# A change to a kernel

A Trainium2 kernel in raw Bass. Each change is traced through the code before it is run; then its result is given, and at the end why.

## The inputs

From the reference program:

~~~python
D_MODEL = 1024
BATCH = 1
SEQ = 256
DEPTH = 2
D_MIX = D_MODEL
RET_HEADS = 4
RET_HEAD_DIM = 128
RET_WIDTH = RET_HEADS * RET_HEAD_DIM
RET_CHUNK = 128
GDN_HEADS = 4
GDN_HEAD_DIM = 128
GDN_WIDTH = GDN_HEADS * GDN_HEAD_DIM
GDN_CHUNK = 64
CONV_K = 5
D_FF = 2816
MEM_LEN = 256
XATTN_HEADS = 4
XATTN_HEAD_DIM = D_MODEL // XATTN_HEADS
ROPE_BASE = 10000.0
NORM_EPS = 1e-6
N_SUBLAYERS = 4
IN_COLS = 4 * RET_WIDTH + 4 * GDN_WIDTH + 4 * GDN_HEADS
IN_SPLITS = (RET_WIDTH, 2 * RET_WIDTH, 3 * RET_WIDTH, 4 * RET_WIDTH,
             4 * RET_WIDTH + 3 * GDN_WIDTH, 4 * RET_WIDTH + 4 * GDN_WIDTH,
             4 * RET_WIDTH + 4 * GDN_WIDTH + 2 * GDN_HEADS)
DEPTH_2 = 1
SSM_EXPAND = 2
SSM_D_INNER = SSM_EXPAND * D_MODEL
SSM_HEAD_DIM = 64
SSM_N_HEADS = SSM_D_INNER // SSM_HEAD_DIM
SSM_N_GROUPS = 4
SSM_D_STATE = 128
SSM_CONV = 4
SSM_CHUNK = 128
SSM_CONV_DIM = SSM_D_INNER + 2 * SSM_N_GROUPS * SSM_D_STATE
ATT_HEAD_DIM = 128
ATT_HEADS_PER_GROUP = 4
def setup_inputs(seed=0):
    out = dict(first_inputs(seed))
    for name, value in second_inputs(seed + 1).items():
        if name != "x":
            out[name + "_2"] = value
    return out
def setup_inputs(seed=0):
    import zlib
    import numpy as np
    out = dict(_drawn_inputs(seed))
    spreads = {}
    factors = {'gdn_norm': 3.676,
     'norm_mix_2': 3.123,
     'b_gate_2': 22.393,
     'conv_b_2': 8.0,
     'd_skip_2': 30.528,
     'ssm_norm_2': 5.119,
     'norm_ffn_2': 3.335}
    for name, (base, spread) in spreads.items():
        noise = np.random.default_rng([zlib.crc32(name.encode()), seed]).standard_normal(out[name].shape)
        drawn = base * np.exp(spread * noise) if base else spread * noise
        out[name] = __import__('jax').numpy.asarray(drawn.astype(out[name].dtype))
    for name, factor in factors.items():
        out[name] = (out[name] * factor).astype(out[name].dtype)
    return out
~~~

## The kernel

This version passes the check below. Parts that the changes do not touch are left out, as marked.

~~~python
from contextlib import ExitStack
import numpy as np
import concourse.bass as bass
from concourse import mybir
F32 = mybir.dt.float32
F32R = mybir.dt.float32r
I32 = mybir.dt.int32
AF = mybir.ActivationFunctionType
ALU = mybir.AluOpType
AX = mybir.AxisListType.X
P = 128
SEQ = 256
NT = SEQ // P
D = 1024
KT = D // P
# ... lines 16 to 19 left out
EPS = 1e-6
UNIT = 2048
RING = 3
LAYER_UNITS = 102
FFN_UNITS = 3 * CH
# ... lines 25 to 29 left out
TWO_PI = 2.0 * np.pi
C_IDENT, C_ONES, C_UI, C_LI = 0, 128, 256, 384
C_REL = 512
C_INV = 1024
C_LEN = 1032
# ... lines 35 to 65 left out
    half = np.arange(64, dtype=np.float32)
    inv = (np.float32(10000.0) ** (-half / np.float32(64))).astype(np.float32)
    ang = (np.arange(SEQ, dtype=np.float32)[None, :] * inv[:, None]).astype(np.float64)
# ... lines 69 to 74 left out
    def count(self, name, k=1):
        self.n[name] = self.n.get(name, 0) + k
        return self.value(name, self.n[name])
    def skip(self, name, k=1):
        self.n[name] = self.n.get(name, 0) + k
    def value(self, name, value):
        return value if self.i is None else self.i * self.per[name] + value
# ... lines 82 to 87 left out
        self.before = dict(self.p.n)
# ... lines 89 to 102 left out
def build(nc, a, out, stop=99, dump=None):
    ctx = ExitStack()
    with ctx:
        def sb(name, shape, dt=F32):
            return ctx.enter_context(nc.sbuf_tensor(name, shape, dt))
        sems = {}
# ... lines 109 to 112 left out
        sems = Sems()
        raw = [sb(f"raw{i}", [P, UNIT]) for i in range(RING)]
# ... lines 115 to 117 left out
        uT = [sb("uT_hi", [P, KT, SEQ], F32R), sb("uT_lo", [P, KT, SEQ], F32R)]
        mT = [sb("memT_hi", [P, KT, SEQ], F32R), sb("memT_lo", [P, KT, SEQ], F32R)]
        hT = [sb("hT_hi", [P, 4, SEQ], F32R), sb("hT_lo", [P, 4, SEQ], F32R)]
        rows = sb("rows", [P, 3, D])
        cst = sb("cst", [P, C_LEN])
        lvl = sb("lvl", [P, 7 * P], mybir.dt.bfloat16)
        msk4 = sb("msk4", [P, 4, P], mybir.dt.bfloat16)
        small = sb("small", [P, 488])
        st = sb("st", [P, 64])
        A = 15616
        arena = sb("arena", [P, A])
        bank = [ctx.enter_context(nc.psum_tensor(f"bank{i}", [P, 512], F32)) for i in range(8)]
        ident = cst[:, C_IDENT:C_IDENT + P]
        ones = cst[:, C_ONES:C_ONES + P]
        UI = cst[:, C_UI:C_UI + P]
        LI = cst[:, C_LI:C_LI + P]
        def view(off, *dims):
            n = int(np.prod(dims))
            v = arena[:, off:off + n]
            if len(dims) == 2:
                return v.rearrange("p (a b) -> p a b", a=dims[0])
            if len(dims) == 3:
                return v.rearrange("p (a b c) -> p a b c", a=dims[0], b=dims[1])
# ... lines 141 to 146 stand in the diff
        memx = view(11312, NT, D)
        cin = view(0, 12, 260)
        sq = view(0, 8, 256)
# ... lines 150 to 170 left out
        cosT = sb("cosT", [P, SEQ])
        sinT = sb("sinT", [P, SEQ])
# ... lines 173 to 187 left out
        ysb = view(13568, NT, D)
# ... lines 189 to 198 left out
        Z_DT, Z_AL, Z_DS, Z_CW, Z_CB, Z_BG, Z_WD = 0, 32, 64, 96, 192, 216, 232
# ... lines 200 to 205 left out
        @block.sync
# ... lines 207 to 217 stand in the diff
                    sp.dma_start(raw[s][:], a["w"][i * RING + (RING + s)]).then_inc(sems[f"raw_landed{s}"], 16)
            sp.wait_ge(sems["out_ready"], 1)
            sp.dma_start(out[0].rearrange("(t p) d -> p t d", p=P), x[:]).then_inc(sems["stored"], 16)
            sp.wait_ge(sems["stored"], 16)
        @block.gpsimd
        def _(pool):
# ... lines 224 to 230 left out
        def _(act):
            p = Prog(act)
            state = {"split": 0, "row": 0}
            def fn(o, i, f, **k):
                return act.activation(o, i, f, **k)
# ... lines 236 to 243 left out
                        act.wait_ge(sems["unit_done"], p.value("unit_done", n - RING + 1))
# ... lines 245 to 248 left out
            def row():
                r = state["row"]
                if r < N_ROWS:
# ... lines 252 to 270 stand in the diff
                for n, b in enumerate(banks):
# ... lines 272 to 286 stand in the diff
                    fn(sg[q], bank[4 + 2 * q][:, :], AF.Silu).then_inc(sems["silu_gate"], 1)
                    split()
                    act.wait_ge(sems["ff_product"], p.count("ff_product"))
                    fn(hT[0][:, 2 * q:2 * q + 2, :], hb[q].rearrange("p (a b) -> p a b", a=2), AF.Copy)\
# ... lines 291 to 303 stand in the diff
                       "ff_product": 2}
                s0 = state["split"]
                with p.loop((CH - 5) // 2, per):
                    chunk(3, u0 + 8)
                    chunk(4, u0 + 11)
                state["split"] = s0 + 6 * ((CH - 5) // 2)
# ... lines 310 to 348 stand in the diff
                m0 = base + FFN_UNITS
                split_to(m0)
                act.wait_ge(sems["conv_pad"], p.count("conv_pad"))
                for j in range(6):
                    act.wait_ge(sems["unit_done"], p.value("unit_done", m0 + j + 1))
                    fn(cin[:, 2 * j:2 * j + 2, 2:258], bank[j][:, :].rearrange("p (a b) -> p a b", a=2), AF.Copy)\
                        .then_inc(sems["conv_in"], 1)
# ... lines 356 to 359 left out
                    act.wait_ge(sems["unit_done"], p.value("unit_done", u + 1))
# ... lines 361 to 370 left out
                    act.wait_ge(sems["unit_done"], p.value("unit_done", u + 1))
# ... lines 372 to 387 left out
                for g in range(3):
# ... lines 389 to 391 left out
                    if g < 2:
                        fn(sq[:, 4 * g:4 * g + 4, :], cout[:, 4 * g:4 * g + 4, :], AF.Square).then_inc(sems["squares"], 1)
                    else:
                        fn(st[:, 50:51], cout[:, 8, 0:1], AF.Copy).then_inc(sems["v_ready"], 1)
# ... lines 396 to 409 stand in the diff
                for j in range(4):
                    u = m0 + 16 + j
                    split_to(u)
                    act.wait_ge(sems["unit_done"], p.value("unit_done", u + 1))
# ... lines 414 to 419 left out
                for pair in range(2):
# ... lines 421 to 427 left out
                    for l in range(1, 7):
                        for s in range(2):
                            act.wait_ge(sems[f"act_bank{4 * s}"], p.count(f"act_bank{4 * s}"))
                            fn(G[s][0], bank[4 * s][:, :].rearrange("p (a b) -> p a b", a=4), AF.Copy)\
                                .then_inc(sems[f"act_read{4 * s}"], 1)
                    for s in range(2):
                        act.wait_ge(sems[f"act_bank{4 * s + 1}"], p.count(f"act_bank{4 * s + 1}"))
# ... lines 435 to 441 stand in the diff
                    act.wait_ge(sems["unit_done"], p.value("unit_done", u + 1))
                    fn(vx[:, :, j * 256:(j + 1) * 256], bank[j][:, :].rearrange("p (a b) -> p a b", a=2), AF.Copy)\
                        .then_inc(sems[f"act_read{j}"], 1)
# ... lines 445 to 455 stand in the diff
                for j in range(4):
                    u = m0 + 28 + j
                    split_to(u)
                    act.wait_ge(sems["unit_done"], p.value("unit_done", u + 1))
# ... lines 460 to 462 left out
                for h in range(HEADS):
                    act.wait_ge(sems["xmax"], p.count("xmax"))
                    for t in range(NT):
                        r = fn(px[h % 2][:, t, :], bank[4 + h % 2][:, t * 256:(t + 1) * 256], AF.Exp, scale=1.0 / 16,
                               bias=st[:, 2 * h + t + 12:2 * h + t + 13], accum_out=st[:, 2 * h + t + 20:2 * h + t + 21])
                    r.then_inc(sems["xexp"], 1)
                    act.wait_ge(sems[f"act_bank{6 + h % 2}"], p.count(f"act_bank{6 + h % 2}"))
                    fn(pxT[h % 2], bank[6 + h % 2][:, :].rearrange("p (a b) -> p a b", a=2), AF.Copy)\
                        .then_inc(sems[f"act_read{6 + h % 2}"], 1)
                    act.wait_ge(sems[f"act_bank{h % 2}"], p.count(f"act_bank{h % 2}"))
                    fn(uT[0][:, 2 * h:2 * h + 2, :], bank[h % 2][:, :].rearrange("p (a b) -> p a b", a=2), AF.Copy)\
# ... lines 474 to 483 stand in the diff
                row()
                last = ffn(base + 69)
# ... lines 486 to 492 stand in the diff
                return bank[b][:, :].rearrange("p (a b) -> p a b", a=2)
# ... lines 494 to 500 stand in the diff
            row()
# ... lines 502 to 509 left out
            for g in range(SSM_GROUPS):
# ... lines 511 to 513 left out
                    act.wait_ge(sems["unit_done"], p.value("unit_done", u + j + 1))
                    fn(cin2[:, 2 * j:2 * j + 2, 3:259], half2(2 + j), AF.Copy).then_inc(sems["conv_in"], 1)
                for j in range(2):
                    split_to(u + 3 + j)
                    act.wait_ge(sems["unit_done"], p.value("unit_done", u + 4 + j))
# ... lines 519 to 534 left out
                for hp in range(4):
                    act.wait_ge(sems["ssm_arg"], p.count("ssm_arg"))
                    fn(Eb[hp % 2], Eb[hp % 2], AF.Exp).then_inc(sems["ssm_decay"], 1)
# ... lines 538 to 544 stand in the diff
                for j in range(9):
                    g, kind = j // 3, j % 3
                    split_to(u + j)
                    act.wait_ge(sems["unit_done"], p.value("unit_done", u + j + 1))
# ... lines 549 to 559 left out
                for hh in range(2):
                    o = 48 * hh
                    gf = gat[:, :, :].rearrange("p a b -> p (a b)")
                    for g in range(3):
                        act.wait_ge(sems["att_max"], p.count("att_max"))
                        for t in range(NT):
                            c = o + 2 * g + t
                            r = fn(Pb[hh][:, g, t, :], Pb[hh][:, g, t, :], AF.Exp, bias=gf[:, c:c + 1],
                                   accum_out=gf[:, c + 6:c + 7])
# ... lines 569 to 578 left out
            for j in range(8):
                u = b2 + 38 + j
                split_to(u)
                act.wait_ge(sems["unit_done"], p.value("unit_done", u + 1))
                for q in range(2):
                    i = 2 * j + q
                    r = fn(gates[:, i, :], bank[j][:, q * SEQ:(q + 1) * SEQ], AF.Sigmoid,
                           bias=small[:, Z_BG + i:Z_BG + i + 1])
# ... lines 587 to 591 left out
            act.wait_ge(sems["mixed"], p.count("mixed"))
# ... lines 593 to 599 stand in the diff
            last = ffn(b2 + 60)
# ... lines 601 to 607 stand in the diff
            state = {"row": 0}
            tt, ts, stt = dve.tensor_tensor, dve.tensor_scalar, dve.scalar_tensor_tensor
# ... lines 610 to 613 left out
                return rows[:, r % 3, :]
# ... lines 615 to 621 stand in the diff
                    dve.wait_ge(sems["hi_part"], p.count("hi_part"))
# ... lines 623 to 640 stand in the diff
                    dve.wait_ge(sems["unit_done"], p.value("unit_done", g + 2))
                    tt(hb[q], sg[q], bank[5 + 2 * q][:, :], ALU.mult).then_inc(sems["ff_product"], 1)
                    dve.drain()
                    dve.wait_ge(sems["h_hi"], p.count("h_hi"))
# ... lines 645 to 650 stand in the diff
                    chunk(3, u0 + 8)
# ... lines 652 to 692 stand in the diff
# ... lines 693 to 696 left out
                m0 = base + FFN_UNITS
# ... lines 698 to 712 left out
                        dve.wait_ge(sems["conv_in"], p.count("conv_in"))
# ... lines 714 to 728 left out
                dve.tensor_copy(gat[:, :, 16:24], ab[:, :, 8:16]).then_inc(sems["dve_read0"], 1)
# ... lines 730 to 755 left out
                for t in range(NT):
# ... lines 757 to 770 left out
                    dve.tensor_reduce(st[:, 12 + 4 * t:16 + 4 * t], sqt, AX, ALU.add).then_inc(sems["ret_sq"], 1)
                for t in range(NT):
# ... lines 773 to 779 stand in the diff
# ... lines 780 to 789 left out
                tt(gat[:, :, 40:48], bc[:, :, 8:16], gat[:, :, 24:32], ALU.subtract).then_inc(sems["dve_read0"], 1)
# ... lines 791 to 889 left out
# ... lines 890 to 903 stand in the diff
                prenorm(x)
                lo_parts(uT, (4, 5, 6, 7))
                for h in range(HEADS):
# ... lines 907 to 916 left out
                    for t in range(NT):
                        r = ts(px[h % 2][:, t, :], px[h % 2][:, t, :], den[:, t:t + 1], None, ALU.mult)
                    r.then_inc(sems["xprob"], 1)
# ... lines 920 to 932 stand in the diff
# ... lines 933 to 944 left out
                .then_inc(sems["dve_read0"], 1)
# ... lines 946 to 961 left out
            for g in range(SSM_GROUPS):
                dve.wait_ge(sems["conv_in"], p.count("conv_in", 3))
# ... lines 964 to 979 left out
                dve.tensor_copy(btok, bank[0][:, 256:384]).then_inc(sems["dve_read0"], 1)
# ... lines 981 to 1020 left out
                for c in range(2):
                    tt(ysb[:, c, yc], ytmp[:, c, :], zg[:, c, :], ALU.mult).then_inc(sems["y_raw"], 1)
# ... lines 1023 to 1029 stand in the diff
            gf = gat[:, :, :].rearrange("p a b -> p (a b)")
# ... lines 1031 to 1086 left out
                dve.wait_ge(sems["unit_done"], p.value("unit_done", b2 + 46 + 2 * c + 2))
# ... lines 1088 to 1092 left out
                dve.wait_ge(sems["unit_done"], p.value("unit_done", b2 + 54 + n // 2 + 1))
# ... lines 1094 to 1098 left out
            for n in range(4):
                dve.wait_ge(sems["hi_part"], p.count("hi_part"))
                if n == 0:
                    dve.drain()
# ... lines 1103 to 1110 stand in the diff
                        r.then_inc(sems[("bank_added", "x_ready")[h]], 1)
            add_banks(b2 + 59)
            prenorm(x)
            lo_parts(uT, (4, 5, 6, 7))
# ... lines 1115 to 1121 stand in the diff
        def _(pe):
            p = Prog(pe)
            state = {"unit": 0}
            last_reader = {}
            def acquire(b, reader):
                if reader is None:
                    return
                if b in last_reader:
                    pe.wait_ge(sems[last_reader[b]], p.count(last_reader[b]))
                last_reader[b] = f"{reader}_read{b}" if reader in ("act", "dve") else reader
# ... lines 1132 to 1135 left out
            def unit():
                s = state["unit"] % RING
# ... lines 1138 to 1148 stand in the diff
                r.then_inc(sems["unit_done"], 1)
            def proj_tok(b, reader, src):
# ... lines 1151 to 1158 left out
                r.then_inc(sems["unit_done"], 1)
            def proj_rows(src, k0, first, last):
                w = unit()
                for t in range(NT):
                    for h in range(2):
                        if first:
                            acquire(2 * t + h, "dve")
                        for k in range(2):
                            c = slice(k * D + h * 512, k * D + (h + 1) * 512)
# ... lines 1168 to 1196 stand in the diff
                gate_up(0)
                down(1)
                for b in range(4, 8):
                    del last_reader[b]
                with p.loop((CH - 3) // 2, {"w_lo": 6, "h_lo": 2}):
                    for q in range(2):
                        proj_T(6 - 2 * q, None, src)
                        proj_T(7 - 2 * q, None, src)
                        down(q)
                state["unit"] += 6 * ((CH - 3) // 2 - 1)
                down(0, last=True)
# ... lines 1208 to 1222 stand in the diff
                    proj_tok(b, "tok_out", uT)
# ... lines 1224 to 1390 left out
                        r.then_inc(sems[f"dve_bank{4 * s}"], 1)
# ... lines 1392 to 1406 stand in the diff
                def xscores(h):
# ... lines 1408 to 1438 left out
                for j in range(4):
                    proj_rows(uT, 2 * j, j == 0, j == 3)
# ... lines 1441 to 1447 stand in the diff
            transposes(ub, (4, 5, 6, 7), "u_ready")
# ... lines 1449 to 1458 left out
            for g in range(SSM_GROUPS):
# ... lines 1460 to 1470 left out
                pe.wait_ge(sems["conv_in"], p.count("conv_in", 3))
                pe.wait_ge(sems["tok_out"], p.count("tok_out", 2))
# ... lines 1473 to 1479 stand in the diff
                    ck = slice(c * P, (c + 1) * P)
# ... lines 1481 to 1520 left out
            for pr in range(2):
# ... lines 1522 to 1541 left out
                for hh in range(2):
# ... lines 1543 to 1559 left out
                    r.then_inc(sems[f"act_bank{3 * hh}"], 1)
            for j in range(8):
                proj_T(j, "gates_out", uT)
# ... lines 1563 to 1569 stand in the diff
                    w = unit()
                    for q in range(2):
# ... lines 1572 to 1574 left out
                        src = (mT, uT)[half]
# ... lines 1576 to 1579 left out
                    r.then_inc(sems["unit_done"], 1)
# ... lines 1581 to 1590 left out
                r.then_inc(sems["unit_done"], 1)
            pe.wait_ge(sems["mixed_lo"], p.count("mixed_lo", 4))
            for j in range(4):
                proj_rows(uT, 2 * j, j == 0, j == 3)
# ... lines 1595 to 1601 stand in the diff
    f = {k: np.asarray(t) for k, t in v.items()}
# ... lines 1603 to 1615 left out
    def ffn(g, u, d):
        cols(g[:, 0:256])
        cols(u[:, 0:256])
        for c in range(1, CH):
            cols(g[:, c * 256:(c + 1) * 256])
            cols(u[:, c * 256:(c + 1) * 256])
            rws(d[(c - 1) * 256:c * 256])
        rws(d[(CH - 1) * 256:])
# ... lines 1624 to 1700 left out
~~~

## The check

Each version is built for the chip and then run in the instruction-level simulator with its race detector on. The run must end, and the outputs must be finite and agree with the reference within bounds. A version can fail by a data race, a semaphore race, a deadlock, NaN or inf, wrong values, a read of memory that it has not written, or a refusal by the build. The simulator fills memory that was never written with NaN and refuses most reads of bytes that still belong to an earlier tile.

## Change 1, to the kernel above

~~~diff
--- before.py
+++ after.py
@@ -141,6 +141,9 @@
             return v
         sg = [view(0 + 512 * i, 512) for i in range(2)]
         hb = [view(1024 + 512 * i, 512) for i in range(2)]
+        posi = view(13360, 256).bitcast(I32)
+        turns, angle = view(13616, 256), view(13872, 256)
+        lvl_f32 = view(14128, 7 * P)
         ub = view(6192, NT, D)
         tmpn = view(8240, NT, D)
         junk = view(10288, D)
@@ -207,11 +210,12 @@
         def _(sp):
             p = Prog(sp)
             sp.dma_start(x[:], a["x"]).then_inc(sems["x_in"], 16)
+            sp.dma_start(raw[0][:], a["w"][0]).then_inc(sems["raw_landed0"], 16)
             sp.dma_start(cst[:], a["cst"]).then_inc(sems["cst_in"], 16)
-            sp.dma_start(view(0, 256).bitcast(I32), a["pos"].to_broadcast((P, SEQ))).then_inc(sems["pos_in"], 16)
-            sp.dma_start(view(2048, 7 * P), a["lvl"]).then_inc(sems["lvl_in"], 16)
-            for s in range(RING):
+            for s in range(1, RING):
                 sp.dma_start(raw[s][:], a["w"][s]).then_inc(sems[f"raw_landed{s}"], 16)
+            sp.dma_start(posi, a["pos"].to_broadcast((P, SEQ))).then_inc(sems["pos_in"], 16)
+            sp.dma_start(lvl_f32, a["lvl"]).then_inc(sems["lvl_in"], 16)
             with p.loop(n_units // RING - 1, {"w_lo": RING}) as i:
                 for s in range(RING):
                     sp.wait_ge(sems["w_lo"], p.count("w_lo"))
@@ -252,19 +256,15 @@
                     act.dma_start(rows[:, r % 3, :], a["rows"][r:r + 1, :].to_broadcast((P, D)))\
                         .then_inc(sems[f"row_landed{r % 3}"], 16)
                 state["row"] += 1
-            def rstd_cols(o, i, n):
+            def root(o, i, n, eps=None):
                 act.drain()
-                fn(o, i, AF.Ln, scale=1.0 / n, bias=EPS_AP(i))
-                act.drain()
-                return fn(o, o, AF.Exp, scale=-0.5)
-            def EPS_AP(i):
-                return st[:, 60:61]
-            def prenorm(src, ready, u_last):
+                return fn(o, i, AF.Sqrt, scale=1.0 / n, bias=st[:, 60:61] if eps is None else eps)
+            def prenorm(src, ready):
                 for t in range(NT):
                     if ready:
                         act.wait_ge(sems[ready], p.count(ready))
                     fn(junk[:, :], src[:, t, :], AF.Square, accum_out=st[:, t:t + 1])
-                    rstd_cols(st[:, t:t + 1], st[:, t:t + 1], D).then_inc(sems["rstd"], 1)
+                    root(st[:, t:t + 1], st[:, t:t + 1], D).then_inc(sems["rms"], 1)
             def hi_parts(dst, banks, u_last=None, k0=0):
                 if u_last is not None:
                     act.wait_ge(sems["unit_done"], p.value("unit_done", u_last + 1))
@@ -272,15 +272,21 @@
                     act.wait_ge(sems[f"act_bank{b}"], p.count(f"act_bank{b}"))
                     fn(dst[0][:, k0 + 2 * n:k0 + 2 * n + 2, :], bank[b][:, :].rearrange("p (a b) -> p a b", a=2), AF.Copy)\
                         .then_inc(sems["hi_part"], 1)
-            def postnorm(u_last):
-                act.wait_ge(sems["unit_done"], p.value("unit_done", u_last + 1))
+            def postnorm(u_last, half):
+                fn(st[:, 62:63], st[:, 60:61], AF.Sqrt)
                 for t in range(NT):
+                    if t == 0:
+                        act.wait_ge(sems["first_rows"], p.count("first_rows"))
+                    else:
+                        act.wait_ge(sems["unit_done"], p.value("unit_done", u_last + 1))
                     for h in range(2):
-                        fn(junk[:, h * 512:(h + 1) * 512], bank[2 * t + h][:, :], AF.Square, accum_out=st[:, 4 + h:5 + h])
+                        fn(junk[:, h * 512:(h + 1) * 512], bank[2 * t + h][:, :], AF.Square,
+                           accum_out=st[:, 4 + 2 * t + h:5 + 2 * t + h]).then_inc(sems["squared"], 1)
                     act.drain()
-                    fn(st[:, 2 + t:3 + t], st[:, 4:5], AF.Identity, bias=st[:, 5:6])
-                    rstd_cols(st[:, 2 + t:3 + t], st[:, 2 + t:3 + t], D).then_inc(sems["rstd"], 1)
-            def ffn(u0):
+                    fn(st[:, 2 + t:3 + t], st[:, 4 + 2 * t:5 + 2 * t], AF.Identity, bias=st[:, 5 + 2 * t:6 + 2 * t])
+                    root(st[:, 2 + t:3 + t], st[:, 2 + t:3 + t], D * half * half,
+                         st[:, 60:61] if half == 1.0 else st[:, 61:62]).then_inc(sems["rms"], 1)
+            def ffn(u0, between=None):
                 def chunk(c, g):
                     q = c % 2
                     act.wait_ge(sems["unit_done"], p.value("unit_done", g + 1))
@@ -291,13 +297,14 @@
                         .then_inc(sems["h_hi"], 1)
                     split(2)
                 split_to(u0)
-                chunk_first = u0
                 act.wait_ge(sems["unit_done"], p.value("unit_done", u0 + 1))
                 fn(sg[0], bank[4][:, :], AF.Silu).then_inc(sems["silu_gate"], 1)
                 split()
                 act.wait_ge(sems["ff_product"], p.count("ff_product"))
                 fn(hT[0][:, 0:2, :], hb[0].rearrange("p (a b) -> p a b", a=2), AF.Copy).then_inc(sems["h_hi"], 1)
                 split()
+                if between:
+                    between()
                 chunk(1, u0 + 2)
                 chunk(2, u0 + 5)
                 per = {"unit_done": 6, "raw_landed0": 32, "raw_landed1": 32, "raw_landed2": 32,
@@ -310,39 +317,41 @@
                 chunk(CH - 2, u0 + 3 * (CH - 2) - 1)
                 chunk(CH - 1, u0 + 3 * (CH - 1) - 1)
                 return u0 + 32
+            for _ in range(2):
+                row()
+            act.dma_start(memx, a["mem"]).then_inc(sems["mem_in"], 16)
             act.dma_start(small[:, 0:S_LEN], a["small"][0]).then_inc(sems["small_in"], 16)
-            act.dma_start(memx, a["mem"]).then_inc(sems["mem_in"], 16)
-            for _ in range(3):
-                row()
+            row()
             act.wait_ge(sems["eps_set"], p.count("eps_set"))
             act.wait_ge(sems["x_in"], 16)
-            act.wait_ge(sems["angle"], p.count("angle"))
-            fn(cosT[:, :], view(1024, 256), AF.Sin, scale=0.5)
-            fn(sinT[:, :], view(1024, 256), AF.Sin)
-            act.drain()
-            fn(cosT[:, :], cosT[:, :], AF.Square)
-            act.drain()
-            fn(cosT[:, :], cosT[:, :], AF.Copy, scale=-2.0, bias=1.0).then_inc(sems["trig"], 1)
+            def memory_norm():
+                act.wait_ge(sems["mem_in"], p.count("mem_in", 16))
+                prenorm(memx, None)
+                hi_parts(mT, (0, 1, 2, 3))
+                row()
             for L in range(DEPTH):
                 base = L * LAYER_UNITS
-                prenorm(x, "x_ready" if L else None, None)
+                prenorm(x, "x_ready" if L else None)
                 split_to(base)
                 hi_parts(uT, (4, 5, 6, 7))
                 row()
                 if L:
                     row()
-                if L:
                     act.dma_start(memx, a["mem"]).then_inc(sems["mem_in"], 16)
-                act.wait_ge(sems["mem_in"], p.count("mem_in", 16))
-                prenorm(memx, None, None)
-                hi_parts(mT, (0, 1, 2, 3))
-                row()
-                last = ffn(base)
+                last = ffn(base, memory_norm)
+                if L == 0:
+                    act.wait_ge(sems["angle"], p.count("angle"))
+                    fn(cosT[:, :], angle, AF.Sin, scale=0.5)
+                    fn(sinT[:, :], angle, AF.Sin)
+                    act.drain()
+                    fn(cosT[:, :], cosT[:, :], AF.Square)
+                    act.drain()
+                    fn(cosT[:, :], cosT[:, :], AF.Copy, scale=-2.0, bias=1.0).then_inc(sems["trig"], 1)
                 split_to(last)
-                postnorm(last)
+                postnorm(last, 0.5)
                 if stop == 0:
                     return
-                prenorm(x, "x_ready", None)
+                prenorm(x, "x_ready")
                 hi_parts(uT, (4, 5, 6, 7))
                 row()
                 row()
@@ -396,14 +405,15 @@
                 for j in range(4):
                     b = 4 + j
                     act.wait_ge(sems[f"act_bank{b}"], p.count(f"act_bank{b}"))
+                    fn(sq[:, 2 * j:2 * j + 2, :], bank[b][:, :].rearrange("p (a b) -> p a b", a=2), AF.Ln, bias=st[:, 60:61])\
+                        .then_inc(sems[f"act_read{b}"], 1)
+                act.drain()
+                for j in range(4):
                     o = sq[:, 2 * j:2 * j + 2, :]
-                    fn(o, bank[b][:, :].rearrange("p (a b) -> p a b", a=2), AF.Ln, bias=st[:, 60:61])\
-                        .then_inc(sems[f"act_read{b}"], 1)
-                    act.drain()
                     fn(o, o, AF.Exp, scale=-0.5).then_inc(sems["l2_scale"], 1)
                 for t in range(NT):
                     act.wait_ge(sems["ret_sq"], p.count("ret_sq"))
-                    rstd_cols(st[:, 12 + 4 * t:16 + 4 * t], st[:, 12 + 4 * t:16 + 4 * t], P).then_inc(sems["ret_rstd"], 1)
+                    root(st[:, 12 + 4 * t:16 + 4 * t], st[:, 12 + 4 * t:16 + 4 * t], P).then_inc(sems["ret_rms"], 1)
                 for j in range(4):
                     act.wait_ge(sems[f"act_bank{j}"], p.count(f"act_bank{j}"))
                     fn((ktok if j < 2 else vtok)[:, j % 2, :], bank[j][:, :], AF.Copy).then_inc(sems[f"act_read{j}"], 1)
@@ -435,7 +445,7 @@
                         fn(G[s][2][:, 0:2, :], bank[4 * s + 1][:, 0:256].rearrange("p (a b) -> p a b", a=2), AF.Copy)\
                             .then_inc(sems[f"act_read{4 * s + 1}"], 1)
                 act.wait_ge(sems["gdn_sq"], p.count("gdn_sq"))
-                rstd_cols(st[:, 20:28], st[:, 20:28], P).then_inc(sems["gdn_rstd"], 1)
+                root(st[:, 20:28], st[:, 20:28], P).then_inc(sems["gdn_rms"], 1)
                 for j in range(4):
                     u = m0 + 20 + j
                     split_to(u)
@@ -445,11 +455,11 @@
                 hi_parts(uT, (4, 5, 6, 7))
                 last = m0 + 27
                 split_to(last)
-                postnorm(last)
+                postnorm(last, 1.0)
                 if stop == 1:
                     split(n_units - state["split"])
                     return
-                prenorm(x, "x_ready", None)
+                prenorm(x, "x_ready")
                 hi_parts(uT, (4, 5, 6, 7))
                 row()
                 row()
@@ -474,10 +484,10 @@
                         .then_inc(sems["hi_part"], 1)
                 last = m0 + 35
                 split_to(last)
-                postnorm(last)
+                postnorm(last, 1.0)
                 if stop == 2:
                     return
-                prenorm(x, "x_ready", None)
+                prenorm(x, "x_ready")
                 split_to(base + 69)
                 hi_parts(uT, (4, 5, 6, 7))
                 row()
@@ -486,7 +496,7 @@
                 if L == 0:
                     act.dma_start(small[:, 0:S_LEN], a["small"][1]).then_inc(sems["small_in"], 16)
                 split_to(last)
-                postnorm(last)
+                postnorm(last, 0.5)
                 if stop == 3:
                     return
             def half2(b):
@@ -494,7 +504,7 @@
             act.dma_start(small[:, 0:Z_LEN], a["small2"]).then_inc(sems["small_in"], 16)
             act.dma_start(cosT[:, :], a["rope"][:, 0:SEQ]).then_inc(sems["rope_in"], 16)
             act.dma_start(sinT[:, :], a["rope"][:, SEQ:2 * SEQ]).then_inc(sems["rope_in"], 16)
-            prenorm(x, "x_ready", None)
+            prenorm(x, "x_ready")
             split_to(b2)
             hi_parts(uT, (4, 5, 6, 7))
             row()
@@ -538,7 +548,7 @@
                 for t in range(NT):
                     act.wait_ge(sems["y_raw"], p.count("y_raw"))
                     fn(junk2, ysb[:, t, (g % 2) * 512:(g % 2 + 1) * 512], AF.Square, accum_out=st[:, 10 + t:11 + t])
-                    rstd_cols(st[:, 10 + t:11 + t], st[:, 10 + t:11 + t], 512).then_inc(sems["y_rstd"], 1)
+                    root(st[:, 10 + t:11 + t], st[:, 10 + t:11 + t], 512).then_inc(sems["y_rms"], 1)
             for pr in range(2):
                 u = b2 + 20 + 9 * pr
                 rot = 0
@@ -593,7 +603,7 @@
             for n in range(4):
                 fn(uT[0][:, 2 * n:2 * n + 2, :], mixed[:, 2 * n:2 * n + 2, :], AF.Copy).then_inc(sems["hi_part"], 1)
             split_to(b2 + 59)
-            prenorm(x, "x_ready", None)
+            prenorm(x, "x_ready")
             split_to(b2 + 60)
             hi_parts(uT, (4, 5, 6, 7))
             row()
@@ -601,7 +611,7 @@
             for t in range(NT):
                 act.wait_ge(sems["x_ready"], p.count("x_ready"))
                 fn(junk[:, :], x[:, t, :], AF.Square, accum_out=st[:, t:t + 1])
-                rstd_cols(st[:, t:t + 1], st[:, t:t + 1], D).then_inc(sems["rstd"], 1)
+                root(st[:, t:t + 1], st[:, t:t + 1], D).then_inc(sems["rms"], 1)
         @block.vector
         def _(dve):
             p = Prog(dve)
@@ -615,7 +625,9 @@
             def prenorm(src):
                 w = use_row()
                 for t in range(NT):
-                    dve.wait_ge(sems["rstd"], p.count("rstd"))
+                    dve.wait_ge(sems["rms"], p.count("rms"))
+                    dve.reciprocal(st[:, t:t + 1], st[:, t:t + 1])
+                    dve.drain()
                     stt(ub[:, t, :], src[:, t, :], st[:, t:t + 1], w, ALU.mult, ALU.mult).then_inc(sems["u_ready"], 1)
             def lo_parts(dst, banks):
                 for n, b in enumerate(banks):
@@ -623,18 +635,19 @@
                     k = slice(2 * n, 2 * n + 2)
                     tt(dst[1][:, k, :], bank[b][:, :].rearrange("p (a b) -> p a b", a=2), dst[0][:, k, :].bitcast(F32),
                        ALU.subtract).then_inc(sems[f"dve_read{b}"], 1)
-            def postnorm(u_last, half):
+            def postnorm():
                 w = use_row()
-                dve.wait_ge(sems["unit_done"], p.value("unit_done", u_last + 1))
                 for t in range(NT):
-                    dve.wait_ge(sems["rstd"], p.count("rstd"))
                     for h in range(2):
                         c = slice(h * 512, (h + 1) * 512)
-                        stt(tmpn[:, t, c], bank[2 * t + h][:, :], st[:, 2 + t:3 + t], w[:, c], ALU.mult, ALU.mult)\
-                            .then_inc(sems[f"dve_read{2 * t + h}"], 1)
-                    dve.drain()
-                    stt(x[:, t, :], tmpn[:, t, :], half, x[:, t, :], ALU.mult, ALU.add).then_inc(sems["x_ready"], 1)
-            def ffn(u0):
+                        dve.wait_ge(sems["squared"], p.count("squared"))
+                        tt(tmpn[:, t, c], bank[2 * t + h][:, :], w[:, c], ALU.mult).then_inc(sems[f"dve_read{2 * t + h}"], 1)
+                    dve.wait_ge(sems["rms"], p.count("rms"))
+                    dve.reciprocal(st[:, 2 + t:3 + t], st[:, 2 + t:3 + t])
+                    dve.drain()
+                    stt(x[:, t, :], tmpn[:, t, :], st[:, 2 + t:3 + t], x[:, t, :], ALU.mult, ALU.add).then_inc(sems["x_ready"], 1)
+                p.skip("first_rows")
+            def ffn(u0, between=None):
                 def chunk(c, g):
                     q = c % 2
                     dve.wait_ge(sems["silu_gate"], p.count("silu_gate"))
@@ -645,6 +658,8 @@
                     tt(hT[1][:, 2 * q:2 * q + 2, :], hb[q].rearrange("p (a b) -> p a b", a=2),
                        hT[0][:, 2 * q:2 * q + 2, :].bitcast(F32), ALU.subtract).then_inc(sems["h_lo"], 1)
                 chunk(0, u0)
+                if between:
+                    between()
                 chunk(1, u0 + 2)
                 chunk(2, u0 + 5)
                 with p.loop((CH - 3) // 2, {"unit_done": 6, "silu_gate": 2, "h_hi": 2}):
@@ -652,41 +667,47 @@
                     chunk(4, u0 + 11)
                 return u0 + 32
             dve.memset(st[:, 60:61], EPS)
+            dve.memset(st[:, 61:62], 4 * EPS)
             dve.memset(st[:, 0:60], 0.0).then_inc(sems["eps_set"], 1)
             dve.wait_ge(sems["x_in"], p.count("x_in", 16))
-            dve.wait_ge(sems["cst_in"], p.count("cst_in", 16))
-            dve.wait_ge(sems["pos_in"], p.count("pos_in", 16))
-            posi = view(0, 256).bitcast(I32)
-            ang, kk = view(1024, 256), view(1280, 256)
-            dve.tensor_copy(kk, posi)
-            dve.drain()
-            ts(ang, kk, cst[:, C_INV:C_INV + 1], None, ALU.mult)
-            dve.drain()
-            ts(kk, ang, float(1.0 / TWO_PI), 12582912.0, ALU.mult, ALU.add)
-            dve.drain()
-            ts(kk, kk, 12582912.0, None, ALU.subtract)
-            dve.drain()
-            c1 = 6.28125
-            c2 = float(np.float32(np.round((TWO_PI - c1) * 2 ** 20) / 2 ** 20))
-            c3 = float(np.float32(TWO_PI - c1 - c2))
-            for c in (c1, c2, c3):
-                stt(ang, kk, -c, ang, ALU.mult, ALU.add)
+            def rotary_angles():
+                dve.wait_ge(sems["cst_in"], p.count("cst_in", 16))
+                dve.wait_ge(sems["pos_in"], p.count("pos_in", 16))
+                dve.tensor_copy(turns, posi)
                 dve.drain()
-            ts(ang, ang, float(np.float32(3.1415925)), float(np.float32(-3.1415925)), ALU.min, ALU.max)\
-                .then_inc(sems["angle"], 1)
-            for i, m in enumerate((UI, UI, LI, LI)):
-                dve.tensor_copy(msk4[:, i, :], m)
-            dve.wait_ge(sems["lvl_in"], p.count("lvl_in", 16))
-            dve.tensor_copy(lvl[:, :], view(2048, 7 * P))
-            dve.wait_ge(sems["trig"], p.count("trig"))
-            ts(sinT[:, :], sinT[:, :], cst[:, C_INV + 1:C_INV + 2], None, ALU.mult)
+                ts(angle, turns, cst[:, C_INV:C_INV + 1], None, ALU.mult)
+                dve.drain()
+                ts(turns, angle, float(1.0 / TWO_PI), 12582912.0, ALU.mult, ALU.add)
+                dve.drain()
+                ts(turns, turns, 12582912.0, None, ALU.subtract)
+                dve.drain()
+                c1 = 6.28125
+                c2 = float(np.float32(np.round((TWO_PI - c1) * 2 ** 20) / 2 ** 20))
+                c3 = float(np.float32(TWO_PI - c1 - c2))
+                for c in (c1, c2, c3):
+                    stt(angle, turns, -c, angle, ALU.mult, ALU.add)
+                    dve.drain()
+                ts(angle, angle, float(np.float32(3.1415925)), float(np.float32(-3.1415925)), ALU.min, ALU.max)\
+                    .then_inc(sems["angle"], 1)
+                for i, m in enumerate((UI, UI, LI, LI)):
+                    dve.tensor_copy(msk4[:, i, :], m)
+                dve.wait_ge(sems["lvl_in"], p.count("lvl_in", 16))
+                dve.tensor_copy(lvl[:, :], lvl_f32)
+            def memory_norm():
+                prenorm(memx)
+                lo_parts(mT, (0, 1, 2, 3))
+            def memory_norm_and_tables():
+                memory_norm()
+                rotary_angles()
             for L in range(DEPTH):
                 base = L * LAYER_UNITS
                 prenorm(x)
                 lo_parts(uT, (4, 5, 6, 7))
-                prenorm(memx)
-                lo_parts(mT, (0, 1, 2, 3))
-                postnorm(ffn(base), 0.5)
+                ffn(base, memory_norm if L else memory_norm_and_tables)
+                if L == 0:
+                    dve.wait_ge(sems["trig"], p.count("trig"))
+                    ts(sinT[:, :], sinT[:, :], cst[:, C_INV + 1:C_INV + 2], None, ALU.mult)
+                postnorm()
                 if stop == 0:
                     dve.drain().then_inc(sems["out_ready"], 1)
                     return
@@ -773,7 +794,9 @@
                     ot = rt[t].rearrange("p a b -> p (a b)").rearrange("p (h d) -> p h d", h=4)
                     if t == 0:
                         dve.wait_ge(sems["tok_out"], p.count("tok_out", 6))
-                    dve.wait_ge(sems["ret_rstd"], p.count("ret_rstd"))
+                    dve.wait_ge(sems["ret_rms"], p.count("ret_rms"))
+                    dve.reciprocal(st[:, 12 + 4 * t:16 + 4 * t], st[:, 12 + 4 * t:16 + 4 * t])
+                    dve.drain()
                     tt(ot, ot, st[:, 12 + 4 * t:16 + 4 * t][:, :, None].to_broadcast((P, 4, P)), ALU.mult)
                     dve.drain()
                     tt(osb[:, t, 0:512], osb[:, t, 0:512], rt[t].rearrange("p a b -> p (a b)"), ALU.mult)\
@@ -890,14 +913,15 @@
                 dve.tensor_reduce(st[:, 20:28], k8, AX, ALU.add).then_inc(sems["gdn_sq"], 1)
                 gn = small[:, S_GN:S_GN + P][:, None, :].to_broadcast((P, 8, P))
                 tt(v8, v8, gn, ALU.mult)
-                dve.wait_ge(sems["gdn_rstd"], p.count("gdn_rstd"))
+                dve.wait_ge(sems["gdn_rms"], p.count("gdn_rms"))
+                dve.reciprocal(st[:, 20:28], st[:, 20:28])
                 dve.drain()
                 tt(v8, v8, st[:, 20:28][:, :, None].to_broadcast((P, 8, P)), ALU.mult)
                 dve.drain()
                 for t in range(NT):
                     tt(osb[:, t, 512:1024], osb[:, t, 512:1024], vtok[:, t, :], ALU.mult).then_inc(sems["mix_ready"], 1)
                 lo_parts(uT, (4, 5, 6, 7))
-                postnorm(m0 + 27, 1.0)
+                postnorm()
                 if stop == 1:
                     dve.drain().then_inc(sems["out_ready"], 1)
                     return
@@ -920,13 +944,14 @@
                     dve.wait_ge(sems["hi_part"], p.count("hi_part"))
                     tt(uT[1][:, 2 * h:2 * h + 2, :], bank[h % 2][:, :].rearrange("p (a b) -> p a b", a=2),
                        uT[0][:, 2 * h:2 * h + 2, :].bitcast(F32), ALU.subtract).then_inc(sems[f"dve_read{h % 2}"], 1)
-                postnorm(m0 + 35, 1.0)
+                postnorm()
                 if stop == 2:
                     dve.drain().then_inc(sems["out_ready"], 1)
                     return
                 prenorm(x)
                 lo_parts(uT, (4, 5, 6, 7))
-                postnorm(ffn(base + 69), 0.5)
+                ffn(base + 69)
+                postnorm()
                 if stop == 3:
                     dve.drain().then_inc(sems["out_ready"], 1)
                     return
@@ -1023,7 +1048,9 @@
                 if g % 2 == 0:
                     w = use_row()
                 for c in range(2):
-                    dve.wait_ge(sems["y_rstd"], p.count("y_rstd"))
+                    dve.wait_ge(sems["y_rms"], p.count("y_rms"))
+                    dve.reciprocal(st[:, 10 + c:11 + c], st[:, 10 + c:11 + c])
+                    dve.drain()
                     stt(ysb[:, c, yc], ysb[:, c, yc], st[:, 10 + c:11 + c], w[:, yc], ALU.mult, ALU.mult)\
                         .then_inc(sems["y_ready"], 1)
             dve.wait_ge(sems["amask_in"], p.count("amask_in", 16))
@@ -1103,8 +1130,11 @@
                 k = slice(2 * n, 2 * n + 2)
                 tt(uT[1][:, k, :], mixed[:, k, :], uT[0][:, k, :].bitcast(F32), ALU.subtract).then_inc(sems["mixed_lo"], 1)
             def add_banks(u_last):
-                dve.wait_ge(sems["unit_done"], p.value("unit_done", u_last + 1))
                 for t in range(NT):
+                    if t == 0:
+                        dve.wait_ge(sems["first_rows"], p.count("first_rows"))
+                    else:
+                        dve.wait_ge(sems["unit_done"], p.value("unit_done", u_last + 1))
                     for h in range(2):
                         c = slice(h * 512, (h + 1) * 512)
                         r = tt(x[:, t, c], bank[2 * t + h][:, :], x[:, t, c], ALU.add)
@@ -1115,7 +1145,9 @@
             add_banks(ffn(b2 + 60))
             w = use_row()
             for t in range(NT):
-                dve.wait_ge(sems["rstd"], p.count("rstd"))
+                dve.wait_ge(sems["rms"], p.count("rms"))
+                dve.reciprocal(st[:, t:t + 1], st[:, t:t + 1])
+                dve.drain()
                 r = stt(x[:, t, :], x[:, t, :], st[:, t:t + 1], w, ALU.mult, ALU.mult)
             r.then_inc(sems["out_ready"], 1)
         @block.tensor
@@ -1138,11 +1170,15 @@
                 pe.wait_ge(sems["w_lo"], p.count("w_lo"))
                 state["unit"] += 1
                 return whi[s], wlo[s]
-            def proj_T(b, reader, src):
+            def proj_T(b, reader, src, arriving=()):
                 acquire(b, reader)
                 w = unit()
                 for j in range(2):
                     for k in range(KT):
+                        if arriving and j == 0 and k % 2 == 0 and arriving[k // 2] != b:
+                            n = arriving[k // 2]
+                            pe.wait_ge(sems[f"dve_read{n}"], p.count(f"dve_read{n}"))
+                            del last_reader[n]
                         c = slice(k * 256 + j * P, k * 256 + (j + 1) * P)
                         r = mm3(bank[b][:, j * SEQ:(j + 1) * SEQ], (w[0][:, c], w[1][:, c]),
                                 (src[0][:, k, :], src[1][:, k, :]), k == 0, k == KT - 1)
@@ -1168,29 +1204,35 @@
                             tk = slice(t * P, (t + 1) * P)
                             r = mm3(bank[2 * t + h][:, :], (src[0][:, k0 + k, tk], src[1][:, k0 + k, tk]),
                                     (w[0][:, c], w[1][:, c]), first and k == 0, last and k == 1)
+                        if last and t == 0 and h == 1:
+                            r.then_inc(sems["first_rows"], 1)
                 r.then_inc(sems["unit_done"], 1)
-            def transposes(src, banks, ready, count=NT):
-                pe.wait_ge(sems[ready], p.count(ready, count))
-                for n, b in enumerate(banks):
-                    acquire(b, "dve")
-                    for k in range(2):
-                        for t in range(NT):
+            def transposes(src, banks, ready, counts=(1, 1)):
+                for t in range(NT):
+                    pe.wait_ge(sems[ready], p.count(ready, counts[t]))
+                    for n, b in enumerate(banks):
+                        if t == 0:
+                            acquire(b, "dve")
+                        for k in range(2):
                             f = (2 * n + k) * P
                             r = pe.transpose(bank[b][:, k * SEQ + t * P:k * SEQ + (t + 1) * P], src[:, t, f:f + P], ident)
-                    r.then_inc(sems[f"act_bank{b}"], 1)
+                        if t == NT - 1:
+                            r.then_inc(sems[f"act_bank{b}"], 1)
             def split_ready(banks=(4, 5, 6, 7)):
                 for b in banks:
                     pe.wait_ge(sems[f"dve_read{b}"], p.count(f"dve_read{b}"))
                     del last_reader[b]
-            def ffn(src):
-                def gate_up(q):
-                    proj_T(4 + 2 * q, "silu_gate", src)
+            def ffn(src, between=None):
+                def gate_up(q, arriving=()):
+                    proj_T(4 + 2 * q, "silu_gate", src, arriving)
                     proj_T(5 + 2 * q, "ff_product", src)
                 def down(q, first=False, last=False):
                     pe.wait_ge(sems["h_lo"], p.count("h_lo"))
                     proj_rows(hT, 2 * q, first, last)
-                gate_up(0)
+                gate_up(0, (4, 5, 6, 7))
                 gate_up(1)
+                if between:
+                    between()
                 down(0, first=True)
                 for b in (4, 5):
                     del last_reader[b]
@@ -1208,15 +1250,12 @@
             pe.wait_ge(sems["cst_in"], 16)
             for L in range(DEPTH):
                 transposes(ub, (4, 5, 6, 7), "u_ready")
-                transposes(ub, (0, 1, 2, 3), "u_ready")
-                split_ready()
-                ffn(uT)
+                ffn(uT, lambda: transposes(ub, (0, 1, 2, 3), "u_ready"))
                 if stop == 0:
                     return
                 transposes(ub, (4, 5, 6, 7), "u_ready")
-                split_ready()
                 for j in range(6):
-                    proj_T(j, "conv_in", uT)
+                    proj_T(j, "conv_in", uT, () if j else (4, 5, 6, 7))
                 for b in (6, 7, 0, 1):
                     proj_T(b, "dve", uT)
                 for b in (2, 3, 4, 5, 6, 7):
@@ -1392,15 +1431,15 @@
                 for j in range(4):
                     proj_tok(j, "act", mT)
                 transposes(osb, (4, 5, 6, 7), "mix_ready")
-                split_ready()
                 for j in range(4):
+                    pe.wait_ge(sems[f"dve_read{4 + j}"], p.count(f"dve_read{4 + j}"))
+                    del last_reader[4 + j]
                     proj_rows(uT, 2 * j, j == 0, j == 3)
                 if stop == 1:
                     return
                 transposes(ub, (4, 5, 6, 7), "u_ready")
-                split_ready()
                 for j in range(4):
-                    proj_T(j, "act", uT)
+                    proj_T(j, "act", uT, () if j else (4, 5, 6, 7))
                 for j in range(4):
                     pe.wait_ge(sems[f"act_read{j}"], p.count(f"act_read{j}"))
                     del last_reader[j]
@@ -1441,7 +1480,6 @@
                 if stop == 2:
                     return
                 transposes(ub, (4, 5, 6, 7), "u_ready")
-                split_ready()
                 ffn(uT)
                 if stop == 3:
                     return
@@ -1473,7 +1511,7 @@
                 for b in range(2, 7):
                     del last_reader[b]
                 if g == 2:
-                    transposes(ysb, (0, 1, 2, 3), "y_ready", 4)
+                    transposes(ysb, (0, 1, 2, 3), "y_ready", (3, 1))
                 pe.wait_ge(sems["conv_silu"], p.count("conv_silu"))
                 acquire(0, "dve")
                 for c in range(2):
@@ -1563,7 +1601,7 @@
             pe.wait_ge(sems["gates_out"], p.count("gates_out", 8))
             for b in range(8):
                 del last_reader[b]
-            transposes(ysb, (0, 1, 2, 3), "y_ready", 4)
+            transposes(ysb, (0, 1, 2, 3), "y_ready", (3, 1))
             split_ready((0, 1, 2, 3))
             for c in range(4):
                 for half in range(2):
@@ -1595,7 +1633,6 @@
             for b in range(4):
                 del last_reader[b]
             transposes(ub, (4, 5, 6, 7), "u_ready")
-            split_ready()
             ffn(uT)
 _ORDER = []
 def pack(v):
~~~

### Trace

1. Hunks in order.
- Arena: new views posi 13360–13615, turns 13616–13871, angle 13872–14127, lvl_f32 14128–15023.
- SP: raw[0] ahead of cst; pos and lvl go to the new views.
- ACT helpers: `root` (Sqrt, semaphore rms) replaces Ln/Exp; postnorm waits first_rows, increments squared, uses st 4..7, 61, 62; `between` hook in ffn.
- ACT main: rows first, memory_norm after chunk 0, Sin block after the first ffn.
- ACT l2 scale: four Ln, one drain, four Exp; ret_rms, gdn_rms, y_rms renamed.
- DVE: reciprocal after each rms wait; postnorm rewritten; memset of st 61; rotary_angles inside the first ffn; add_banks waits first_rows.
- PE: `arriving` waits in proj_T; first_rows increment; transposes wait per t; memory transposes inside ffn; split_ready dropped at five places; y_ready counts (3, 1).

2. New views. All end below A = 15616. memx spans 11312–13359, junk 10288–11311, sg/hb 0–2047, ub 6192–8239, tmpn 8240–10287: none overlaps. ysb (13568 onward) overlaps, but its writes come in the second model, on DVE, many semaphore waits after rotary_angles and after `trig`. Other views are left out. Writers: posi and lvl_f32 by DMA (waits pos_in, lvl_in at 16), turns and angle by DVE with drains, read by ACT after `angle`.

3. Arithmetic. With half = 0.5, root gives sqrt(ss/(D/4) + 4·EPS) = 2·sqrt(ss/D + EPS); the reciprocal is 0.5·rstd, matching the removed `half` factor. Sqrt has a loose budget according to the Trainium skill, "ScalarE: Activation LUTs", with a measured maximum of 58 ULP, small against a norm scale. VectorE's reciprocal is the form that page recommends.

4. The memsets. `dve.memset(st[:, 61:62], 4 * EPS)` precedes the memset that carries eps_set, as column 60 does. ACT first reads column 61 in postnorm, after many later DVE increments (ff_product). Column 62 is written only by the warm-up Sqrt in the printed lines; consecutive writes of it have `act.drain()` calls between them.

5. First ffn, bank and ub order. PE: transposes wait u_ready 1, then 2; act_bank4..7 fire on the t = 1 pass. gate_up(0): `acquire(4, "silu_gate")` waits dve_read4 = 1 before bank 4 is overwritten. At j = 0: k = 0 is skipped (arriving[0] == b, covered by the acquire), k = 2, 4, 6 wait dve_read5, 6, 7 and delete the readers. Each uT pair k is read only after its lo part is written. proj_T(5) and gate_up(1) find no last_reader and need none.

6. memory_norm overwrites ub. DVE runs it after chunk(0), which waited unit_done from PE, later than all x transposes. ACT writes st 0 and 1 again after waiting ff_product, which DVE incremented after its x prenorm reads. Ordered.

7. Is there a cycle around `between`? PE transposes of memory wait u_ready 3, 4; these need rms 3, 4 from ACT, reached after split, ff_product 1, h_hi 1 and split. PE before that needs units 0–3. In the steady ACT chunk, splits number 1 + 2; at chunk 0 they are split_to(u0) plus two. The look-ahead of split_to is left out. In the old order PE ran gate_up(1) (units 2, 3) before down(0), and ACT chunk(1) first waits `unit_done` u0+3, with its split after that. Does unit 3 get split before memory_norm? If split_to(u0) covered only unit u0, the two splits reach u0+2, and unit u0+3 would be split in chunk(1), after memory_norm's hi_parts, which waits act_bank0 from the transposes that follow gate_up(1). That would be a cycle. The wait in split is `unit_done ≥ n - RING + 1`, and the last chunk(CH-1) issues three splits, followed by `split_to(last)`. Splits inside ffn: 2 + 3·10 = 32. With `split_to(u)` followed at once by a wait for unit u done, split_to(u) covers at least unit u. In chunk(1), `split()` then a wait on ff_product, which needs unit g+1 = u0+3; `split(2)` follows. With look-ahead a, the last unit split before chunk(1) is u0+a+2.

8. Fixing a. Chunk 0 waits unit_done u0+1, then splits unit n = u0+a+1, whose own wait is unit_done ≥ n−2 = u0+a−1. In chunk 1, after waiting u0+3, the split is n = u0+a+3, needing u0+a+1; split(2) reaches u0+a+5, needing u0+a+3, while h_hi for chunk 1 is already issued. PE order is g0 u0 g1 u1 d0 g2 u2 d1, so no value a ≤ 2 blocks there. With a = 0, chunk 1 splits u0+3 just before ff_product needs it, which is consistent with passing code; with a = 1, it splits u0+4. Both fit the printed lines. The 32 splits after split_to end at u0+a+32: with a = 0 exactly the last unit u0+32; with a = 1 or 2 they run into the next phase's units. The final ffn(b2 + 60) has no split_to after it, and its last unit ends the weights; a split past the end inside that call must be guarded in unseen lines. With a ring of three weight slots, prefetching two units ahead is what the `n - RING + 1` wait allows. The deciding lines (236–248) are left out, so a cycle is not shown by the printed code; it exists only for a = 0.

9. The single `split()` placed after the Silu whose unit_done wait is g+1, and `split(2)` after ff_product (unit_done g+2 and onward): for a split after unit g done with no stall, n−2 ≤ g+1 gives u0+a+1 ≤ u0+3 in chunk 1, so a ≤ 2. This fits a = 2 tightly but does not exclude a = 0.

10. postnorm. first_rows fires on the last matmul into bank 1; matmuls complete in order (Trainium skill, "PSUM — Partial Sum Buffer"). ACT reads bank 0, increments squared; DVE then reads bank 0 while ACT reads bank 1; banks differ, and ACT never returns to a bank. Banks 2, 3 are read after unit_done. Counts: ACT counts eight first_rows, DVE skips eight, add_banks then waits 9 and 10, matching PE's ninth and tenth last proj_rows.

11. junk halves: t = 0 and t = 1 writes are separated by `act.drain()`. The prenorm Square that follows comes after root's drain. st 4..7 are read after the drain. DVE's reciprocal of st 2+t follows rms; ACT's next write of it is phases later, behind x_ready. tmpn is written, drained, then read. x is rewritten after ACT's earlier reads, through rms.

12. add_banks: at t = 0 DVE writes x while PE continues into banks 2, 3: disjoint. The increment per (t, h) is unchanged.

13. transposes of ysb: y_ready arrives in order (g0,c0), (g0,c1), (g1,c0), (g1,c1); three increments cover all of t = 0, four cover t = 1. mix_ready comes once per t, on the final DVE instruction for that t.

14. proj_rows j waits dve_read(4+j) before reading uT pair 2j. proj_T(0, …, arriving) waits all four, since none equals 0. Banks 0–3 in ffn: the memory transposes acquire as "dve", and down(0, first) waits dve_read0..3, which also orders mT for later reads.

15. l2 scale: Ln writes four disjoint sq pairs, drain, then Exp in place. The gdn reciprocal precedes the existing drain. Row order per engine: x row, then memory row, as before; use_row is left out.

16. Weighing. No fault follows from the printed lines. The riskiest spot is the PE wait for unit u0+3 ahead of the memory transposes, which rests on the unseen split_to; the riskiest new access is the early read of banks 0, 1, closed by the first_rows wait and `dve.wait_ge(sems["squared"], ...)`. The forecast is a pass, with deadlock the main alternative.

Verdict before the run: it passes the check (chance of passing: 66 in 100).

### Result

The version passed the check.

## Why change 1 passed

A near version failed with a data race:

~~~text
PsumBankConflict: PSUM bank conflict (core 0): DVE READ(bank0) and the earlier Activation READ(bank0) both use PSUM bank 0, partitions 0-31, and nothing orders them: the earlier instruction is Activation instruction #86 and engine DVE is only synchronized with Activation instructions through #84.
Prior Instruction I-300 : ACT Activation wait:S[first_rows]>=1 out=[dt.float32@arena_set+10288:[[15616, 128], [1, 512]], dt.float32@st_set+4:[[64, 128], [1, 1]]] in=[dt.float32@bank0_set:[[512, 128], [1, 512]], 0, 1, 0] func=ActivationFunctionType.Square 
[cut]
~~~

From that version to this one (the hunks that bear on the fault; 4 others are left out):

~~~diff
--- before.py
+++ after.py
@@ -282,5 +282,5 @@
                     for h in range(2):
                         fn(junk[:, h * 512:(h + 1) * 512], bank[2 * t + h][:, :], AF.Square,
-                           accum_out=st[:, 4 + 2 * t + h:5 + 2 * t + h])
+                           accum_out=st[:, 4 + 2 * t + h:5 + 2 * t + h]).then_inc(sems["squared"], 1)
                     act.drain()
                     fn(st[:, 2 + t:3 + t], st[:, 4 + 2 * t:5 + 2 * t], AF.Identity, bias=st[:, 5 + 2 * t:6 + 2 * t])
@@ -636,13 +636,10 @@
                     tt(dst[1][:, k, :], bank[b][:, :].rearrange("p (a b) -> p a b", a=2), dst[0][:, k, :].bitcast(F32),
                        ALU.subtract).then_inc(sems[f"dve_read{b}"], 1)
-            def postnorm(u_last):
+            def postnorm():
                 w = use_row()
                 for t in range(NT):
-                    if t == 0:
-                        dve.wait_ge(sems["first_rows"], p.count("first_rows"))
-                    else:
-                        dve.wait_ge(sems["unit_done"], p.value("unit_done", u_last + 1))
                     for h in range(2):
                         c = slice(h * 512, (h + 1) * 512)
+                        dve.wait_ge(sems["squared"], p.count("squared"))
                         tt(tmpn[:, t, c], bank[2 * t + h][:, :], w[:, c], ALU.mult).then_inc(sems[f"dve_read{2 * t + h}"], 1)
                     dve.wait_ge(sems["rms"], p.count("rms"))
@@ -650,4 +647,5 @@
                     dve.drain()
                     stt(x[:, t, :], tmpn[:, t, :], st[:, 2 + t:3 + t], x[:, t, :], ALU.mult, ALU.add).then_inc(sems["x_ready"], 1)
+                p.skip("first_rows")
             def ffn(u0, between=None):
                 def chunk(c, g):
~~~

The version holds because DVE's rewritten `postnorm` no longer waits for the norm before touching PSUM, yet still never reads a bank together with ACT. Earlier, `dve.wait_ge(sems["rstd"], p.count("rstd"))` stood ahead of the bank reads and placed them after both of ACT's Squares for that t. The change moves the `rms` wait behind the reads and replaces that protection with `.then_inc(sems["squared"], 1)` on each Square and `dve.wait_ge(sems["squared"], p.count("squared"))` before each `tt(tmpn[:, t, c], bank[2 * t + h][:, :], ...)`. Each call gives four increments and four waits, banks 0, 1, 2, 3 in the same order on both engines. `p.skip("first_rows")` keeps DVE's count level, so `add_banks` waits for 9 and 10.

In the near version both engines waited only on PE, through `first_rows` and `unit_done`. The message names the result: ACT's Square I-300 with `wait:S[first_rows]>=1` reads bank0, DVE reads bank0, partitions 0-31, and nothing orders them. The deciding rule comes from the message and agrees with the Trainium skill, "PSUM — Partial Sum Buffer": two engines on one bank and quadrant at once collide, read against read included, and readers get wrong data. The pass is a simulator result; the chip was not run.

The trace in hindsight. Step 10 decided it: DVE reads each bank only after ACT's `squared` increment for that bank, and its counts hold (4 postnorms × 2 layers = 8, then 9 and 10). Step 1 miscounts: the diff removes `split_ready()` at six places, not five. Steps 7 to 9 rested on the left-out `split` and `split_to`; the run ending settles that no cycle forms around `between`. By step 7's own argument a look-ahead of 0 would have closed one, so the pass rules that value out and step 8's remark that a = 0 is consistent with passing code does not hold for the new order; which larger value holds stays open. Step 2 (other arena views), step 4 (other users of column 62) and step 15 (`use_row`) also rested on left-out lines; the pass shows no race or wrong value there in the simulator. Step 3's Sqrt accuracy on the chip: not run.

To carry over. When a change moves one engine's PSUM read ahead of a wait that used to follow another engine's read of the same bank, check that a semaphore orders the two readers per bank; a shared wait on the matmul orders each against PE but not against each other.
